# A change to a kernel

A Trainium2 kernel in Tile. Each change is traced through the code before it is run; then its result is given, and at the end why.

## The inputs

From the reference program:

~~~python
D_MODEL = 2048
BATCH = 1
SEQ = 512
DEPTH = 1
DEC_BATCH = 1
DEC_SEQ = 256
PAST_LEN = 128
SSM_WIDTH = 1024
SSM_GROUP = 16
SSM_GROUPS = SSM_WIDTH // SSM_GROUP
SSM_STATE = 64
ATT_HEADS = 4
ATT_HEAD_DIM = 128
ATT_V_DIM = 2 * ATT_HEAD_DIM
ATT_QK_WIDTH = ATT_HEADS * 2 * ATT_HEAD_DIM
ATT_WIDTH = ATT_HEADS * ATT_V_DIM
Q_BLOCK = 128
NUM_BUCKETS = 32
MAX_DISTANCE = 128
PLE_DIM = 256
IN_WIDTH = 2 * SSM_WIDTH + 2 * ATT_QK_WIDTH + 2 * ATT_WIDTH + 2 * D_MODEL
EPS = 1e-6
kernel_name = "hybrid_s5_diffattn_encoder"
_first_inputs = setup_inputs
_narrow_inputs = setup_inputs
~~~

The reference program's inputs, by name, type and shape:

~~~text
x_prompt: float32 [1, 512, 2048]
x_sample: float32 [1, 256, 2048]
p_prompt: float32 [1, 1, 512, 256]
p_sample: float32 [1, 1, 256, 256]
rel_bias: float32 [32, 4]
norm_g: float32 [1, 2048]
w_in: float32 [1, 2048, 10240]
ssm_lambda_re: float32 [1, 2, 64, 64]
ssm_lambda_im: float32 [1, 2, 64, 64]
ssm_log_dt: float32 [1, 2, 64]
ssm_b_re: float32 [1, 2, 64, 64, 16]
ssm_b_im: float32 [1, 2, 64, 64, 16]
ssm_c_re: float32 [1, 2, 64, 16, 64]
ssm_c_im: float32 [1, 2, 64, 16, 64]
ssm_d: float32 [1, 1024]
glu_w: float32 [1, 1024, 1024]
glu_b: float32 [1, 1024]
lam_q1: float32 [1, 128]
lam_k1: float32 [1, 128]
lam_q2: float32 [1, 128]
lam_k2: float32 [1, 128]
subln_g: float32 [1, 256]
w_branch_s: float32 [1, 1024, 2048]
w_branch_a: float32 [1, 1024, 2048]
w_out: float32 [1, 2048, 2048]
ple_norm_g: float32 [1, 2048]
ple_gate_w: float32 [1, 2048, 2048]
ple_proj_w: float32 [1, 256, 2048]
final_g: float32 [2048]
~~~

## The kernel

This version passes the check below. Parts that the changes do not touch are left out, as marked.

~~~python
from collections import deque
from contextlib import ExitStack
import numpy as np
import concourse.bass as bass
from concourse import mybir
F32 = mybir.dt.float32
F32R = mybir.dt.float32r
I32 = mybir.dt.int32
AF = mybir.ActivationFunctionType
ALU = mybir.AluOpType
T = 768
NT = 6
HT = 384
D = 2048
EPS = 1e-6
G = 64
FB = 11
S5_PACE = 0.75
IDLE, MPS, ID2 = 5, 2, 2
CONSTS = (("ident", 128), ("norm_g", 16), ("mask16", 16), ("ssm_d", 8), ("final_g", 16), ("glu_b", 8), ("subg", 2),
          ("ple_g", 16), ("lamv", 4))
SEQS = ((0, 64), (64, 32))
class Lane:
    def __init__(self):
        self.q = deque()
    def add(self, gen):
        self.q.append(gen)
    def adv(self, part):
        while self.q:
            try:
                next(self.q[0])
                return
            except StopIteration:
                self.q.popleft()
                if part == "P":
                    return
def build(tc, d, dbg=None):
    nc = tc.nc
    es = ExitStack()
    with es:
        es.enter_context(tc.manual_schedule())
        _build(tc, nc, d, es, dbg)
def _build(tc, nc, d, es, dbg):
    SB = dict(reuse_waits="tile")
    cp = es.enter_context(tc.tile_pool(name="const", bufs=1, side="right"))
    wp = es.enter_context(tc.tile_pool(name="wst", bufs=3, side="right"))
    rawp = es.enter_context(tc.tile_pool(name="raw", bufs=4, side="right"))
    ar = es.enter_context(tc.tile_pool(name="arena", bufs=1, side="right"))
    sm = es.enter_context(tc.tile_pool(name="small", bufs=4, side="right"))
    st_es = ExitStack()
    spool = {}
    def open_stage(n):
        st_es.close()
        spool["p"] = st_es.enter_context(tc.tile_pool(name="stage", bufs=n, side="right"))
    open_stage(4)
    qp_es = ExitStack()
    qpool = {}
    ps = es.enter_context(tc.tile_pool(name="ps", bufs=1, space=bass.MemoryType.PSUM))
    dr = es.enter_context(tc.tile_pool(name="dr", bufs=1, space=bass.MemoryType.DRAM))
    def act(out, in_, func=AF.Copy, **kw):
        return nc.scalar.activation(out=out, in_=in_, func=func, **kw)
    def tt(out, a, b, op):
        return nc.vector.tensor_tensor(out=out, in0=a, in1=b, op=op)
    def ts(out, a, s1, s2=None, op0=ALU.mult, op1=None):
        if op1 is None:
            return nc.vector.tensor_scalar(out=out, in0=a, scalar1=s1, scalar2=None, op0=op0)
        return nc.vector.tensor_scalar(out=out, in0=a, scalar1=s1, scalar2=s2, op0=op0, op1=op1)
    def stt(out, a, s, b, op0, op1):
        return nc.vector.scalar_tensor_tensor(out=out, in0=a, scalar=s, in1=b, op0=op0, op1=op1)
    def mm(out, lhsT, rhs, start, stop, **kw):
        return nc.tensor.matmul(out, lhsT, rhs, start=start, stop=stop, **kw)
    def bank(i, name):
        return ps.tile([128, 512], F32, tag=f"b{i}", name=name)
    def dma(out, in_):
        return nc.sync.dma_start(out=out, in_=in_)
    M, A_, S_ = ALU.mult, ALU.add, ALU.subtract
    def split(h, l, x):
        act(h, x)
        tt(l, x, h.bitcast(F32), S_)
    lanes = []
    slot = [0]
    pend = []
    def later(fn, n=1):
        pend.append((slot[0] + n, fn))
    pace = [0.5]
    open_ = [False, 0.0]
    def slot_e():
        if open_[0]:
            return
        open_[0] = True
        slot[0] += 1
        due = [f for s, f in pend if s <= slot[0]]
        pend[:] = [(s, f) for s, f in pend if s > slot[0]]
        for f in due:
            f()
        for ln in lanes:
            ln.adv("E")
    def slot_p():
        open_[1] += pace[0]
        if open_[1] >= 1:
            open_[0] = False
            open_[1] -= 1
            for ln in lanes:
                ln.adv("P")
    def flush():
        for _, f in pend:
            f()
        pend.clear()
    consts = cp.tile([128, sum(n for _, n in CONSTS)], F32, name="consts")
    def cload(name):
        lo = 0
        for k, n in CONSTS:
            if k == name:
                return consts[:, lo:lo + n]
            lo += n
# ... lines 116 to 123 left out
    mhalf = cp.tile([128, NT], F32, name="mhalf")
    nc.vector.memset(mhalf, -0.5)
    def rsqrt_mean(out, ss, n):
        m = sm.tile(list(ss.shape), F32, tag="rsm", name="rsm")
        ts(m, ss, 1.0 / n, EPS, M, A_)
        nc.gpsimd.tensor_tensor(out=out, in0=m, in1=mhalf[:, :ss.shape[1]], op=ALU.pow)
    def dram(name, shape):
        return dr.tile(list(shape), F32, name="d_" + name)
# ... lines 132 to 140 left out
    dk = dram("k", (1024, T))
    dqq = dram("qq", (1024, T))
    dv = dram("v", (4, 128, NT * 256))
    dz = dram("z", (1024, 240))
    dbias = dram("bias", (4, 128, 1024))
# ... lines 146 to 148 left out
    def next_banks(n):
        r = [(rot[0] + i) % rot[1] for i in range(n)]
        rot[0] = (rot[0] + n) % rot[1]
        return r
# ... lines 153 to 155 left out
    def wload(j, parts=1):
        if j < len(pieces):
            blk, pi = pieces[j]
            r = rawp.tile([128, 1024], F32, tag="raw", name=f"raw{j}")
            blk.load(r, pi) if isinstance(blk, Quad) else None
            for i in range(0 if isinstance(blk, Quad) else parts):
                c = slice(i * 1024 // parts, (i + 1) * 1024 // parts)
                dma(r[:, c], blk.pieces[pi][:, c])
            raws[j] = r
            nloaded[0] = j + 1
    def more():
        wload(nloaded[0])
    def wsplit(j, parts=1, also=()):
        if j < len(pieces):
            r = raws.pop(j)
            h = wp.tile([128, 1024], F32R, tag="wh", name=f"wh{j}")
            l = wp.tile([128, 1024], F32R, tag="wl", name=f"wl{j}")
            for i in range(parts):
                c = slice(i * 1024 // parts, (i + 1) * 1024 // parts)
                split(h[:, c], l[:, c], r[:, c])
                if also:
                    split(*also[i])
            halves[j] = (h, l)
    HALVES = ((0, HT), (HT, T))
    def diag(items, *stages):
        for i in range(len(items) + len(stages) - 1):
            for k, f in enumerate(stages):
                if 0 <= i - k < len(items):
                    f(*items[i - k])
    class Feat:
        def __init__(self, wname, blk, K, xs, evac, rngs=HALVES, pre=None, post=None):
            n = K // 8
            self.pieces = [d[wname][blk * n + i] for i in range(n)]
            self.K, self.xs, self.evac, self.rngs = K, xs, evac, rngs
            self.pre, self.post, self.wait = pre, post, 0
        def begin(self):
            self.acc = [bank(b, "acc")[:, :r[1] - r[0]] for b, r in zip(next_banks(len(self.rngs)), self.rngs)]
        def mms(self, pi, sub, wh, wl):
            xh, xl = self.xs
            for kk in range(2 * sub, 2 * sub + 2):
                k = pi * 8 + kk
                w = slice(kk * 128, kk * 128 + 128)
                for i, (ww, xx) in enumerate(((wl, xh), (wh, xl), (wh, xh))):
                    for acc, (lo, hi) in zip(self.acc, self.rngs):
                        mm(acc, ww[:, w], xx[k][:, lo:hi], start=(k == 0 and i == 0),
                           stop=(k == self.K - 1 and i == 2))
        def end(self):
            self.evac([(slice(*r), a) for a, r in zip(self.acc, self.rngs)])
    class Proj:
        def __init__(self, wname, i, xs, evac):
            self.pieces = [d[wname][i]]
            self.i, self.xs, self.evac = i, xs, evac
            self.pre = self.post = None
            self.wait = 0
        def begin(self):
            pass
        def mms(self, pi, sub, wh, wl):
            xh, xl = self.xs
            for b in (sub,):
                acc = [bank(i, "acc") for i in next_banks(2)]
                for k in range(2):
                    w = slice((2 * b + k) * 128, (2 * b + k + 1) * 128)
                    for i, (ww, xx) in enumerate(((wh, xh), (wl, xh), (wh, xl))):
                        for a, (lo, hi) in zip(acc, HALVES):
                            mm(a[:, :HT], ww[:, w], xx[k][:, lo:hi], start=(k == 0 and i == 0),
                               stop=(k == 1 and i == 2))
                self.evac(4 * self.i + b, acc)
        def end(self):
            pass
    class Tok:
        def __init__(self, wname, first, xs, evac, order=(0, 1, 2, 3)):
            self.pieces = [d[wname][first + i] for i in order]
            self.xs, self.evac, self.order = xs, evac, order
            self.pre = self.post = None
            self.wait = 0
        def begin(self):
            bks = [bank(b, "acc") for b in next_banks(3)]
            self.acc = [bks[i // 2][:, i % 2 * 256:i % 2 * 256 + 256] for i in range(NT)]
        def mms(self, pi, sub, wh, wl):
            xh, xl = self.xs
            for kk in (sub,):
                k = self.order[pi] * 4 + kk
                n = pi * 4 + kk
                w = slice(kk * 256, kk * 256 + 256)
                for t in range(NT):
                    tk = slice(t * 128, (t + 1) * 128)
                    for i, (xx, ww) in enumerate(((xh, wl), (xl, wh), (xh, wh))):
                        mm(self.acc[t], xx[k][:, tk], ww[:, w], start=(n == 0 and i == 0 and t % 2 == 0),
                           stop=(n == 15 and i == 2), skip_group_check=True)
        def end(self):
            self.evac(list(enumerate(self.acc)))
    def store(dst, st, add):
        if add:
            nc.gpsimd.dma_start(out=dst, in_=st, accum_op=A_)
        else:
            dma(dst, st)
    class Part:
        def __init__(self, wname, blk, half, xs, dst, add):
            self.pieces = [d[wname][blk * 2 + half]]
            self.half, self.xs, self.dst, self.add = half, xs, dst, add
            self.pre = self.post = None
            self.wait = 0
        def begin(self):
            self.acc = [bank(b, "acc")[:, :HT] for b in next_banks(2)]
        def mms(self, pi, sub, wh, wl):
            xh, xl = self.xs
            for kk in range(2 * sub, 2 * sub + 2):
                k = 8 * self.half + kk
                w = slice(kk * 128, kk * 128 + 128)
                for i, (ww, xx) in enumerate(((wl, xh), (wh, xl), (wh, xh))):
                    for acc, (lo, hi) in zip(self.acc, HALVES):
                        mm(acc, ww[:, w], xx[k][:, lo:hi], start=(kk == 0 and i == 0), stop=(kk == 7 and i == 2))
        def end(self):
            st = stg()
            for i in range(2):
                act(st[:, i * HT:(i + 1) * HT], self.acc[i])
            later(lambda: store(self.dst, st, self.add))
    qbanks = [0, 1, 2, 3]
    events = []
    prod = [0]
    def run_events(every=False):
        due = [f for n, f in events if every or n <= prod[0]]
        events[:] = [(n, f) for n, f in events if not (every or n <= prod[0])]
        for f in due:
            f()
    class Quad:
        def __init__(self, wname, blks, half, xs, ts_, dsts):
            self.pieces = [d[wname][b * 2 + half] for b in blks]
            self.half, self.xs, self.t, self.dsts = half, xs, ts_, dsts
            self.pre = self.post = None
            self.w = {}
        def load(self, r, pi):
            n1, n2 = self.pieces
            if pi == 0:
                dma(r, n1)
            else:
                dma(r[:, 0:512], n2[:, 512:1024])
                dma(r[:, 512:1024], n1[:, 0:512])
        def step(self, n, j):
# ... lines 295 to 297 left out
            def wtile(tag, pool=wp, dt=F32R):
                return pool.tile([128, 1024], dt, tag=tag, name=tag)
# ... lines 300 to 326 left out
        def begin(self):
            a, b, c, f = qbanks
            self.A, self.B, self.C = (bank(i, "acc")[:, :HT] for i in (a, b, c))
            qbanks[:] = [f, b, a, c]
        def product(self, n):
# ... lines 332 to 338 left out
            wh, wl = self.w[wn]
            for kk in range(4):
                h, l = self.t[mov, kk] if mov else (xh[o + k0 + kk], xl[o + k0 + kk])
                h, l = h[:, cols], l[:, cols]
                c = slice(kk * 128, kk * 128 + 128)
                for i, (ww, xx) in enumerate(((wl, h), (wh, l), (wh, h))):
                    mm(acc, ww[:, c], xx, start=bool(first and kk == 0 and i == 0), stop=(kk == 3 and i == 2),
                       skip_group_check=True)
            e = lambda k, f: events.append((prod[0] + k, f))
            lo, hi = slice(0, HT), slice(HT, T)
            if n == 0:
                def f():
                    self.o1 = stg()
                    act(self.o1[:, lo], self.A)
# ... lines 353 to 356 left out
                def f():
                    self.o2 = stg()
                    act(self.o2[:, lo], self.A, AF.Copy, scale=-1.0)
                e(1, f)
            elif n == 3:
                def f():
                    self.o3 = stg()
                    act(self.o3[:, hi], self.C)
# ... lines 365 to 367 left out
            elif n == 5:
                e(1, lambda: act(self.o3[:, lo], self.C))
                def f():
                    store(self.dsts[1], self.o3, self.half)
                    store(self.dsts[1], self.o2, True)
                e(2, f)
            else:
                e(1, lambda: act(self.o1[:, hi], self.A))
                e(2, lambda: store(self.dsts[0], self.o1, self.half))
    def slot_tile(tag, dt=F32R):
        return ar.tile([128, T], dt, tag=tag, name=tag)
    blocks = []
    stage = {}
    def stg():
        return spool["p"].tile([128, T], F32, tag="s", name="stg")
    R = cp.tile([128, T], F32, name="R")
    ones = cp.tile([128, 128], F32, name="ones")
    nc.vector.memset(ones, 1.0)
    def token_scale(acc, rs, pes_tag):
        yield
        sp = bank(6, "ssps")
        for t in range(NT):
            mm(sp[:, 2 * t:2 * t + 2], acc[:, t * 128:(t + 1) * 128], ones[:, 0:2], True, True)
        yield
# ... lines 392 to 406 left out
    rs_x = cp.tile([128, NT], F32, name="rs_x")
    ax_es = ExitStack()
    ax = ax_es.enter_context(tc.tile_pool(name="ax", bufs=1, side="left", **SB))
    praw = ax.tile([128, 2, T], F32, tag="xr", name="praw", bufs=4)
    ph = [ax.tile([128, T], F32R, name=f"ph{k}") for k in range(2)]
    pl = [ax.tile([128, T], F32R, name=f"pl{k}") for k in range(2)]
    xraw = {}
    def x_load(i):
        if i < 8:
            xraw[i] = ax.tile([128, 2, T], F32, tag="xr", name="xr", bufs=4)
            dma(xraw[i], d["xT"][:, 2 * i:2 * i + 2])
    def x_gen():
        sqs = []
        accs = [ax.tile([128, T], F32, name=f"sqa{i}") for i in range(2)]
        def add(k, sq):
            e = nc.vector if k % 2 else nc.gpsimd
            a = accs[k % 2]
            if k < 2:
                e.tensor_copy(out=a, in_=sq)
            else:
                e.tensor_tensor(out=a, in0=a, in1=sq, op=A_)
        for s in range(10):
# ... lines 429 to 438 left out
            if 0 < s < 9:
                for i in range(2):
                    k = 2 * s - 2 + i
                    sq = ax.tile([128, T], F32, tag="sq", name="sq", bufs=3)
# ... lines 443 to 454 left out
    def ev_pp(b, acc):
        s = ax.tile([128, T], F32, tag="pps", name="pps", bufs=6)
        act(s[:, :HT], acc[0][:, :HT])
        nc.vector.tensor_copy(out=s[:, HT:], in_=acc[1][:, :HT])
        later(lambda: dma(dpp[b * 128:(b + 1) * 128, :], s))
# ... lines 460 to 462 left out
    def ev_sx(b):
        def f(it):
            st = stg()
            o = st.rearrange("p (s k) -> p k s", s=8)
            v = lambda a: a.rearrange("p (k s) -> p k s", s=8)
            diag(it, lambda r, acc: tt(o[:, r.start // 8:r.stop // 8], v(acc), v(R[:, r]), M))
            def put():
                for g in range(8):
                    dma(dsx.rearrange("(s c) (g k) -> c s g k", c=16, k=96)[:, :, 8 * b + g, :],
                        st[16 * g:16 * g + 16].rearrange("p (s k) -> p s k", s=8))
            later(put)
        return f
    SX, SZ, Q_, K_, AZ, GS, GA = 0, 8, 16, 24, 32, 40, 56
    hx = (hh, hl)
    heads = set()
    PLAIN = (GA + 12, GA + 13, GA + 14, GA + 15)
    tx = {}
    def t_prep(p):
        raw = {}
# ... lines 482 to 490 left out
        def out(m, k, x):
            h, l = slot_tile(free.pop(0)), slot_tile(free.pop(0))
            act(h, x)
            tt(l, x, h.bitcast(F32), S_)
            tx[m, k] = h, l
# ... lines 496 to 514 left out
    def x_load2(ks):
        for k in ks:
            xraw2[k] = stg()
            dma(xraw2[k], d["xT"][:, 8 + k])
    def x_split2(ks):
        for k in ks:
            x, g = xraw2.pop(k), norm_g[:, 8 + k:9 + k]
            hh[8 + k], hl[8 + k] = slot_tile(f"a{k}"), slot_tile(f"a{16 + k}")
            act(hh[8 + k], x, AF.Copy, scale=g)
            stt(hl[8 + k], x, g, hh[8 + k].bitcast(F32), M, S_)
# ... lines 525 to 539 left out
            def put():
                for i in range(2):
                    dma(dv[h][:, i * T:(i + 1) * T], st[i])
# ... lines 543 to 546 left out
    def rows(blk):
        for dst, first, n in ((dsz, SZ, 8), (dqq, Q_, 8), (dk, K_, 8), (daz, AZ, 8), (dgs, GS, 16), (dga, GA, 16)):
            if first <= blk < first + n:
                return dst[(blk - first) * 128:(blk - first + 1) * 128, :]
    def ev_raw(dst):
        def f(it):
            st = stg()
            for r, acc in it:
                act(st[:, r], acc)
            later(lambda: dma(dst, st))
        return f
# ... lines 558 to 585 left out
    end_b2 = len(blocks)
    s5c = {}
    def s5_params(sp):
        pes = ExitStack()
        pp = pes.enter_context(tc.tile_pool(name="prep", bufs=1, side="left", **SB))
        F = [128, G]
        def t_(name, shape=F, dt=F32):
            return pp.tile(list(shape), dt, name="p_" + name)
# ... lines 594 to 648 left out
        PI = 3.1415925
# ... lines 650 to 664 left out
        den, d2, nr, kr, ki = t_("den"), t_("d2"), t_("nr"), sp.tile(F, F32, name="kr"), sp.tile(F, F32, name="ki")
# ... lines 666 to 692 left out
        a8r = sp.tile([128, 2, G], F32, name="a8r")
        a8i = sp.tile([128, 2, G], F32, name="a8i")
# ... lines 695 to 698 left out
        tw = sp.tile([128, 2, G, 8], F32, name="tw")
        tq = sp.tile([128, 2, G, 8], F32, name="tq")
# ... lines 701 to 710 left out
        for h in range(4):
            bb = [bank(4, "bb"), bank(5, "bb")] if h % 2 == 0 else [bank(6, "bb"), bank(7, "bb")]
            yield
            for i in range(2):
                mm(bb[i], rb[:, h], oh[:, i * 512:(i + 1) * 512], True, True)
            yield
            o = pp.tile([128, 1024], F32, tag="bo", name="bo", bufs=2)
# ... lines 718 to 723 left out
        yield
        pes.close()
    def s5_half(hf, sp):
        tw, tq, kr, ki = (s5c[k] for k in ("tw", "tq", "kr", "ki"))
        GB = 32 * hf
        St = sp.tile([128, 96, 2, 32], F32, tag="st", name="st")
        us = {}
        def load_u(b):
            if b < 8:
                us[b] = sp.tile([128, 4, 96], F32, tag="u", name="u", bufs=3)
                g = (GB + 4 * b) * 96
                dma(us[b].rearrange("p g k -> p (g k)"), dsx[:, g:g + 384])
# ... lines 736 to 739 left out
        ip = ies.enter_context(tc.tile_pool(name="s5in", bufs=1, side="left", **SB))
        bds = []
        for i in range(2):
            bd = ip.tile([128, 2, 4, 32], F32, name=f"bd{i}")
# ... lines 744 to 746 left out
        def load_bc(b):
            if b < 8:
                bcs[b] = ip.tile([128, 4, 4, 16], F32, tag="bc", name="bc", bufs=2)
                dma(bcs[b], d["bc"][:, GB + 4 * b:GB + 4 * b + 4])
# ... lines 751 to 757 left out
        def flat(a):
            return a.rearrange("p g s c -> p g (s c)")
        def tmp2():
            return (ip.tile([128, 4, 8, 16], F32, tag="t1", name="t1"),
                    ip.tile([128, 4, 8, 16], F32, tag="t2", name="t2"))
# ... lines 763 to 782 left out
        def bbar(b):
            g = slice(GB + 4 * b, GB + 4 * b + 4)
            KR = kr[:, g].unsqueeze(2).to_broadcast(R4)
            KI = ki[:, g].unsqueeze(2).to_broadcast(R4)
            bc = bcs[b]
            BR, BI = bc[:, :, 0], bc[:, :, 1]
            bb = ip.tile([128, 2, 4, 16], F32, tag="bb", name="bb")
            u1 = ip.tile(R4, F32, tag="u1", name="u1")
            u2 = ip.tile(R4, F32, tag="u2", name="u2")
# ... lines 792 to 794 left out
            u1 = ip.tile(R4, F32, tag="u1", name="u1")
            u2 = ip.tile(R4, F32, tag="u2", name="u2")
# ... lines 797 to 803 left out
        def put_states(vps, b):
            gs = slice(4 * b, 4 * b + 4)
            for c0, n in SEQS:
                for x in range(2):
                    v = vps[x][:, :HT].rearrange("p (g k) -> p k g", g=4)
                    act(St[0:64, c0 + 1:c0 + n, x, gs], v[0:64, c0:c0 + n - 1])
                    hi, lo = c0 + n - 1, c0
                    act(St[64:128, c0 + 1:c0 + n, x, gs], v[64:128, hi:lo:-1])
        NB = 8
# ... lines 813 to 815 left out
        for b in range(NB + 1):
            if b > 0:
                wt = ip.tile([128, 2, 4, 128], F32, tag="wt", name="wt")
                for x in range(2):
                    act(wt[:, x].rearrange("p g n -> p (g n)"), ctx["wps"][x])
                q = ctx["q"]
                cprod(b - 1, ctx["c"], tq, q, 1, True)
                later(lambda q=q, b=b: dma(dq[hf * 8 + b - 1], q.rearrange("p x g s -> p (x g s)")))
                load_bc(b + 1)
            load_u(b + 1)
            yield
            if b > 0:
                vps = [bank(4, "vps"), bank(5, "vps")]
                for x in range(2):
                    for g in range(4):
                        mm(vps[x][:, g * 96:(g + 1) * 96], wt[:, x, g], us[b - 1][:, g], True, True)
            yield
            if b > 0:
                put_states(vps, b - 1)
            if b < NB:
                w = ip.tile([128, 2, 4, 128], F32, tag="w", name="w")
# ... lines 837 to 846 left out
            if b > 0:
                if (b - 1) % 2 == 0:
                    ctx["kf"] = ip.tile([128, 2, 8, 16], F32, tag="kf", name="kf")
# ... lines 850 to 856 left out
            zp = None
            if b > 0 and b % 2 == 0:
                zp = bank(7, "zp")
                for x in range(2):
# ... lines 861 to 863 left out
            if zp is not None:
                g8 = 4 * hf + b // 2 - 1
                z = ip.tile([128, 15, 16], F32, tag="z", name="z")
# ... lines 867 to 883 left out
            if b < NB:
                q = ctx["q"] = ip.tile([128, 2, 4, 128], F32, tag="q", name="q", bufs=2)
# ... lines 886 to 889 left out
            yield
        ies.close()
        oes = ExitStack()
        op = oes.enter_context(tc.tile_pool(name="s5out", bufs=2, side="left", **SB))
        dz_v = dz.rearrange("(g c) z -> c g z", c=16)
        tps, qs = {}, {}
        def load_q(b):
            if b < NB:
                qs[b] = op.tile([128, 2, 4, 128], F32, tag="q", name="q")
                dma(qs[b].rearrange("p x g s -> p (x g s)"), dq[hf * 8 + b])
        def load_t(i):
            if i < NB:
                tps[i] = op.tile([128, 4, 128], F32, tag="tp", name="tp")
                g = slice(GB + 4 * i, GB + 4 * i + 4)
                for s in range(8):
                    dma(tps[i][16 * s:16 * s + 16], dz_v[:, g, (7 - s) * 16:(7 - s) * 16 + 128])
        a8r = s5c["a8r"][:, :, GB:GB + 32]
        a8i = s5c["a8i"][:, :, GB:GB + 32]
        for m in range(1, 64):
            if m < 32:
# ... lines 910 to 912 left out
                t1 = op.tile(sh, F32, tag="s1", name="s1")
                t2 = op.tile(sh, F32, tag="s2", name="s2")
# ... lines 915 to 919 left out
            else:
                prev, cur = St[:, m - 1], St[:, m]
                sh = [128, 2, 32]
                t1 = op.tile(sh, F32, tag="s1", name="s1")
                t2 = op.tile(sh, F32, tag="s2", name="s2")
# ... lines 925 to 942 left out
        for b in range(NB + 1):
            if prevy is not None:
                pb, yps = prevy
                if pb % 2 == 0:
                    Y = op.tile([128, 8, 96], F32, tag="y", name="y")
# ... lines 948 to 950 left out
                    def st(Y=Y, g0=GB + 4 * pb - 4):
                        for t in range(8):
                            dma(dyr_v[t][:, g0:g0 + 8, :], Y[16 * t:16 * t + 16])
                    later(st)
            if b < NB:
                sb = op.tile([128, 4, 2, 96], F32, tag="sb", name="sb")
# ... lines 957 to 965 left out
            if b < NB:
                yps = [bank(4 + b % 2 * 2 + i, "yps") for i in range(2)]
                tp, q = tps[b], qs.pop(b)
                for gp in range(2):
                    for j in range(3):
                        for i in range(2):
                            g = 2 * gp + i
                            o = yps[i][:, gp * 96:(gp + 1) * 96]
                            if j == 0:
                                mm(o, tp[:, g], us[b][:, g], True, False)
                            else:
                                mm(o, q[:, j - 1, g], sb[:, g, j - 1], False, j == 2)
# ... lines 978 to 981 left out
        yield
        oes.close()
    done = set()
    def s5_all():
        ses = ExitStack()
        sp = ses.enter_context(tc.tile_pool(name="s5", bufs=1, side="left", **SB))
        yield from s5_params(sp)
        while "sx0" not in done:
            yield
            yield
        yield from s5_half(0, sp)
        while "sx1" not in done:
            yield
            yield
        yield from s5_half(1, sp)
        ses.close()
        done.add("s5")
    def gelu():
        ges = ExitStack()
        gp = ges.enter_context(tc.tile_pool(name="gelu", bufs=3, side="left", **SB))
        yz = {}
        def g_load(b):
            if b < 8:
                yz[b] = gp.tile([128, T], F32, tag="y", name="y"), gp.tile([128, T], F32, tag="z", name="z")
                dma(yz[b][0], dyr[b * 128:(b + 1) * 128, :])
                dma(yz[b][1], dsz[b * 128:(b + 1) * 128, :])
# ... lines 1008 to 1010 left out
        for b in range(8):
            y, z = yz.pop(b)
            p = gp.tile([128, T], F32, tag="p", name="p")
            yn = gp.tile([128, T], F32, tag="yn", name="yn")
# ... lines 1015 to 1035 left out
            def st(r=slice(b * 128, b * 128 + 128), yn=yn, z=z):
                dma(dy[r, :], yn)
                dma(dysz[r, :], z)
# ... lines 1039 to 1044 left out
        yield
        ges.close()
    att = {}
    att_es = ExitStack()
    def open_att():
        if "p" not in att:
            att["p"] = att_es.enter_context(tc.tile_pool(name="att", bufs=1, side="left", **SB))
    def atile(tag, shape=(128, T), dt=F32R, bufs=1):
        return att["p"].tile(list(shape), dt, tag=tag, name=tag, bufs=bufs)
    lamv = cload("lamv")
    nlam = cp.tile([128, 1], F32, name="nlam")
    subg8 = cp.tile([128, 2], F32, name="subg8")
    def lam_gen():
        pr = sm.tile([128, 2], F32, tag="lam", name="lampr")
        tt(pr, lamv[:, 0:2], lamv[:, 2:4], M)
        ts(subg8, subg, 0.8)
        yield
        lp = bank(7, "lamps")
        mm(lp[:, 0:2], ones, pr, True, True)
        yield
        e = sm.tile([128, 2], F32, tag="lam", name="lame")
        act(e, lp[:, 0:2], AF.Exp)
        tt(nlam, e[:, 1:2], e[:, 0:1], S_)
        ts(nlam, nlam, -(0.8 - 0.6), None, A_)
        yield
        yield
    def attention():
        open_att()
        while 0 not in heads:
            yield
            yield
        for h in range(4):
            while h not in heads:
                yield
                yield
            yield from att_head(h)
    def att_head(h):
        rw = atile("raw", (128, 2, T), F32)
        dma(rw.rearrange("p a t -> p (a t)"), dv[h])
        tb = atile("tb", (128, 896), F32)
        b0 = dbias[h]
        skew = bass.AP(tensor=b0.tensor, offset=b0.offset + 127, ap=[[1023, 128], [1, 896]])
        dma(tb, skew)
        yield
        yield
        yield
        yield
        vh, vl = atile("vh", (128, NT, 256)), atile("vl", (128, NT, 256))
        f = rw.rearrange("p a t -> p (a t)").rearrange("p (t e) -> p t e", t=NT)
        act(vh, f)
        yield
        yield
        tt(vl, f, vh.bitcast(F32), S_)
        kk, qq = [], []
        for n, src, to in (("k", dk, kk), ("q", dqq, qq)):
            rw = atile("raw", (128, 2, T), F32)
            for c in range(2):
# ... lines 1102 to 1108 left out
                    stt(rw[:, c], rw[:, c], 128.0 ** -0.5, R, M, M)
                else:
                    tt(rw[:, c], rw[:, c], R, M)
            yield
            yield
            for c in range(2):
                to.append((atile(f"{n}h{c}"), atile(f"{n}l{c}")))
                act(to[c][0], rw[:, c])
            yield
            yield
            for c in range(2):
                tt(to[c][1], rw[:, c], to[c][0].bitcast(F32), S_)
        S, P_, SU, W, O, N_ = {}, {}, {}, {}, {}, {}
        def geo(u):
            return (0, 4, 384 - 128 * u) if u < 4 else (512, 2, 384 - 128 * (u - 4))
        def scores(u):
            ko, nk, bo = geo(u)
            n = nk * 128
            S[u] = [bank(4, "s0"), bank(5, "s1")]
            qs = slice(u * 128, (u + 1) * 128)
            for c in range(2):
                (qh, ql), (kh, kl) = qq[c], kk[c]
                ks = slice(ko, ko + n)
                mm(S[u][c][:, :n], qh[:, qs], kl[:, ks], True, False)
                mm(S[u][c][:, :n], ql[:, qs], kh[:, ks], False, False)
                mm(S[u][c][:, :n], qh[:, qs], kh[:, ks], False, True)
        def soft1(u):
            ko, nk, bo = geo(u)
            n = nk * 128
            p = atile("p", (128, 2, 512), F32, bufs=2)
            mx = sm.tile([128, 2], F32, tag="mx", name="mx")
            for c in range(2):
                nc.vector.tensor_tensor_reduce(
                    out=p[:, c, :n], in0=S[u][c][:, :n], in1=tb[:, bo:bo + n], scale=1.0, scalar=-3.0e38,
                    op0=ALU.add, op1=ALU.max, accum_out=mx[:, c:c + 1])
            ts(mx, mx, -1.0)
            P_[u], SU[u] = p, mx
        def expo(u):
            n = geo(u)[1] * 128
            p, mx = P_[u], SU[u]
            su = sm.tile([128, 2], F32, tag="su", name="su")
            for c in range(2):
                act(p[:, c, :n], p[:, c, :n], AF.Exp, bias=mx[:, c:c + 1], accum_out=su[:, c:c + 1])
            SU[u] = su
        def soft2(u):
            n = geo(u)[1] * 128
            p, su = P_[u], SU[u]
            r = sm.tile([128, 2], F32, tag="r", name="r")
            s1 = sm.tile([128, 1], F32, tag="s1", name="s1")
            nc.vector.reciprocal(out=r, in_=su)
            stt(s1, r[:, 1:2], nlam, su[:, 0:1], M, M)
            stt(p[:, 0, :n], p[:, 1, :n], s1, p[:, 0, :n], M, A_)
            SU[u] = r
        def wt_pe(u):
            nk = geo(u)[1]
            W[u] = bank(6, "wt")
            for i in range(nk):
                nc.tensor.transpose(W[u][:, i * 128:(i + 1) * 128], P_[u][:, 0, i * 128:(i + 1) * 128], ident)
        def wt_split(u):
            n = geo(u)[1] * 128
            wh, wl = atile("wth", (128, 512)), atile("wtl", (128, 512))
            split(wh[:, :n], wl[:, :n], W[u][:, :n])
            W[u] = (wh, wl)
        def pv(u):
            ko, nk, _ = geo(u)
            O[u] = bank(7, "o")
            wh, wl = W[u]
            for i in range(nk):
                w = slice(i * 128, (i + 1) * 128)
                t = ko // 128 + i
                mm(O[u][:, :256], wh[:, w], vl[:, t], i == 0, False)
                mm(O[u][:, :256], wl[:, w], vh[:, t], False, False)
                mm(O[u][:, :256], wh[:, w], vh[:, t], False, i == nk - 1)
        def osq(u):
            on = N_[u] = atile("on", (128, 256), F32, bufs=2)
            ss = sm.tile([128, 1], F32, tag="oss", name="oss")
            act(on, O[u][:, :256], AF.Square, scale=SU[u][:, 0:1], accum_out=ss)
            W[u] = ss
        def ors(u):
            rs = sm.tile([128, 1], F32, tag="ors", name="ors")
            rsqrt_mean(rs, W[u], 256)
            W[u] = rs
        def ors2(u):
            tt(W[u], W[u], SU[u][:, 0:1], M)
        def ocopy(u):
            act(N_[u], O[u][:, :256], AF.Copy, scale=W[u])
        def ot_pe(u):
            O[u] = bank(4, "ot")
            for e in range(2):
                nc.tensor.transpose(O[u][:, e * 128:(e + 1) * 128], N_[u][:, e * 128:(e + 1) * 128], ident)
        def ot_out(u):
            ot = atile("ot", (128, 2, 128), F32)
            for e in range(2):
                act(ot[:, e], O[u][:, e * 128:(e + 1) * 128], AF.Copy, scale=subg8[:, e:e + 1])
            dst = do[h * 256:(h + 1) * 256, u * 128:(u + 1) * 128].rearrange("(e p) t -> p e t", p=128)
            later(lambda: dma(dst, ot))
        plan_e = {0: soft1, 1: expo, 2: soft2, 3: wt_split, 5: osq, 6: ors, 7: ors2, 8: ocopy, 10: ot_out}
        plan_p = {-1: scores, 2: wt_pe, 4: pv, 9: ot_pe}
        for m in range(-1, 4 * NT + 8):
            for plan in (plan_e, plan_p):
                for k in sorted(plan, reverse=True):
                    if (m - k) % 4 == 0 and 0 <= (m - k) // 4 < NT:
                        plan[k]((m - k) // 4)
                yield
    yh, yl, y2h, y2l = {}, {}, {}, {}
    yraw = {}
    def y_load():
        for k in range(8):
            yraw[k] = slot_tile(f"a{(8, 24)[k // 4] + k % 4}", F32)
            dma(yraw[k], dy[k * 128:(k + 1) * 128, :])
    def y_split(ks):
        for k in ks:
            yh[k], yl[k] = slot_tile(f"a{k}"), slot_tile(f"a{16 + k}")
            split(yh[k], yl[k], yraw.pop(k))
    def ld_stage(key, src):
        def f():
            stage[key] = stg()
            dma(stage[key], src)
        return f
    def ev_glu(b):
        def f(it):
            st, z = stg(), stage.pop(("ysz", b))
            y2h[b], y2l[b] = slot_tile(f"a{8 + b}"), slot_tile(f"a{24 + b}")
            diag(it, lambda r, acc: act(st[:, r], acc, AF.Sigmoid, bias=glu_b[:, b:b + 1]),
                 lambda r, acc: tt(st[:, r], st[:, r], z[:, r], M),
                 lambda r, acc: act(y2h[b][:, r], st[:, r]),
                 lambda r, acc: tt(y2l[b][:, r], st[:, r], y2h[b][:, r].bitcast(F32), S_))
        return f
    for b in range(8):
        blocks.append(Feat("glu_w", b, 8, (yh, yl), ev_glu(b),
                           pre=ld_stage(("ysz", b), dysz[b * 128:(b + 1) * 128, :])))
    end_c = len(blocks)
    oh_, ol_, tsb, mh, ml, gas = {}, {}, {}, {}, {}, {}
    ypool = {}
    y_es = ExitStack()
    def ytile(i, dt=F32R):
        return ypool["p"].tile([128, T], dt, tag=f"y{i}", name=f"y{i}")
    def o_prep():
        for k in range(8):
            o, z = ytile(16 + k % 4, F32), ytile(20 + k % 4, F32)
            dma(o, do[k * 128:(k + 1) * 128, :])
            dma(z, daz[k * 128:(k + 1) * 128, :])
            yield
            yield
            yield
            yield
            tt(z, z, R, M)
            tt(o, o, z, M)
            act(z, z, AF.Sigmoid)
            tt(o, o, z, M)
            oh_[k], ol_[k] = ytile(k), ytile(8 + k)
            split(oh_[k], ol_[k], o)
            yield
            yield
    def ld_gate(key, src):
        def f():
            g = stage[key] = stg()
            dma(g, src)
            def gate():
                tt(g, g, R, M)
                act(g, g, AF.Sigmoid)
            later(gate, 2)
        return f
    TS = [f"a{i}" for i in range(8)] + [f"a{i}" for i in range(16, 24)]
    def ev_ds(b):
        def f(it):
            tsb[b] = slot_tile(TS[b], F32)
            g = stage.pop(("gs", b))
            diag(it, lambda r, acc: tt(tsb[b][:, r], acc, g[:, r], M))
        return f
    def m_tile(b):
        if b < 8:
            return slot_tile(f"a{8 + b}"), slot_tile(f"a{24 + b}")
        if b < 12:
            return ytile(16 + b - 8), ytile(20 + b - 8)
        return slot_tile(TS[b - 12]), slot_tile(TS[b - 8])
    def ev_da(b):
        def f(it):
            mh[b], ml[b] = m_tile(b)
            g = stage.pop(("ga", b))
            diag(it, lambda r, acc: tt(g[:, r], acc, g[:, r], M),
                 lambda r, acc: tt(g[:, r], g[:, r], tsb[b][:, r], A_),
                 lambda r, acc: act(mh[b][:, r], g[:, r]),
                 lambda r, acc: tt(ml[b][:, r], g[:, r], mh[b][:, r].bitcast(F32), S_))
        return f
# ... lines 1294 to 1296 left out
    for b in range(16):
        blocks.append(Feat("w_a", b, 8, (oh_, ol_), ev_da(b),
                           pre=ld_gate(("ga", b), dga[b * 128:(b + 1) * 128, :])))
    end_d = len(blocks)
    ht, nh, nl = {}, {}, {}
    ef = {}
    rs_h = cp.tile([128, NT], F32, name="rs_h")
    rs_o = cp.tile([128, NT], F32, name="rs_o")
    def sum_squares(name, b, r, sq):
        if b == 0:
            nc.vector.tensor_copy(out=ef[name][:, r], in_=sq[:, r])
        else:
            tt(ef[name][:, r], ef[name][:, r], sq[:, r], A_)
    def hn_split(k):
        if k < 4:
            nh[k], nl[k] = slot_tile(TS[8 + k]), slot_tile(TS[12 + k])
        else:
            nh[k], nl[k] = m_tile(k - 4)
        act(nh[k], ht[k], AF.Copy, scale=ple_g[:, k:k + 1])
        stt(nl[k], ht[k], ple_g[:, k:k + 1], nh[k].bitcast(F32), M, S_)
    def ev_e(b):
        def f(it):
            h = ht[b] = ytile(b, F32)
            x = stage.pop(("x", b))
            diag(it, lambda r, acc: tt(h[:, r], acc, x[:, r], A_),
                 lambda r, acc: act(x[:, r], h[:, r], AF.Square),
                 lambda r, acc: sum_squares("sqh", b, r, x))
            if b < 4:
                later(lambda: hn_split(b), 2)
        return f
# ... lines 1327 to 1329 left out
    def hn_gen():
        for ks in ((4, 5, 6, 7), (8, 9, 10, 11), (12, 13), (14, 15)):
            for k in ks:
                hn_split(k)
            if ks[0] == 14:
                lane.add(token_scale(ef["sqh"], rs_h, "h"))
            yield
            yield
    PRO, SAM = ((0, 512),), ((512, T),)
    def ev_f(b):
        def f(it):
            h, p, st = ht[b], stage.pop(("pp", b)), stg()
            def add():
                diag(it, lambda r, acc: tt(st[:, r], st[:, r], p[:, r], M),
                     lambda r, acc: tt(h[:, r], h[:, r], st[:, r], A_),
                     lambda r, acc: act(p[:, r], h[:, r], AF.Square),
                     lambda r, acc: act(h[:, r], h[:, r], AF.Copy, scale=final_g[:, b:b + 1]))
            diag(it, lambda r, acc: tt(st[:, r], acc, R[:, r], M),
                 lambda r, acc: act(st[:, r], st[:, r], AF.Sigmoid))
            later(add, 1)
            later(lambda: diag(it, lambda r, acc: sum_squares("sqo", b, r, p)), 2)
        return f
    def f_block(b, rngs, post=None):
        lo, hi = rngs[0][0], rngs[-1][1]
        def pre():
            t = stage["pp", b] = stg()
            dma(t[:, lo:hi], dpp[b * 128:(b + 1) * 128, lo:hi])
        return Feat("ple_g_w", b, 16, (nh, nl), ev_f(b), rngs=rngs, pre=pre, post=post)
    def out_prompt():
# ... lines 1359 to 1363 left out
        for t in range(4):
            mm(sp[:, 2 * t:2 * t + 2], ef["sqo"][:, t * 128:(t + 1) * 128], ones[:, 0:2], True, True)
        yield
        rsqrt_mean(rs_o[:, 0:4], sp[:, 0:8].rearrange("p (t x) -> p t x", x=2)[:, :, 0], D)
# ... lines 1368 to 1388 left out
    for b in range(FB, 16):
        blocks.append(f_block(b, PRO, post=(lambda: lane.add(out_prompt())) if b == 15 else None))
    for b in range(FB, 16):
        blocks.append(f_block(b, SAM))
    def out_sample():
        tps = {}
        def tr(t, i, bs, bk=None):
            if (t, i) not in tps:
                tps[t, i] = bank(bk, "otp")
            for b in bs:
                nc.tensor.transpose(tps[t, i][:, b % 4 * 128:b % 4 * 128 + 128],
                                    ht[b][:, 512 + t * 128:640 + t * 128], ident)
# ... lines 1401 to 1406 left out
        for t in range(2):
            o = 512 + t * 128
            mm(sp[:, 2 * t:2 * t + 2], ef["sqo"][:, o:o + 128], ones[:, 0:2], True, True)
        rsqrt_mean(rs_o[:, 4:6], sp[:, 0:4].rearrange("p (t x) -> p t x", x=2)[:, :, 0], D)
        tr(0, 3, (15,))
# ... lines 1412 to 1423 left out
    def quad_of(j):
        return j < len(pieces) and isinstance(pieces[j][0], Quad)
    def ahead(j):
        if j > ahead_of[0]:
            ahead_of[0] = j
            while nloaded[0] < min(j + (6 if quad_of(j + 1) else 5), len(pieces)):
                more()
            if j + 2 < len(pieces) and not quad_of(j + 2) and not quad_of(j + 1):
                wsplit(j + 2)
    def hook(j, n):
        for f in hooks.pop((j, n), ()):
            f()
    def run_quad(blk, j):
        nxt = pieces[j + 2][0] if quad_of(j + 2) else None
        blk.begin()
        for n in range(7):
            prod[0] += 1
            hook(j, n)
            run_events()
            if n == 0:
                if "s2" not in blk.w:
                    blk.step("s2h", j)
                blk.step("s4", j)
# ... lines 1447 to 1458 left out
        ahead_of[0] = j + 1
    def run_blocks(lo, hi):
        j = start_of[lo]
        while j < start_of[hi]:
            blk, pi = pieces[j]
            if isinstance(blk, Quad):
                run_quad(blk, j)
                j += 2
                continue
            if pi == 0:
                if blk.pre:
                    blk.pre()
                blk.begin()
            ahead(j)
            wh, wl = halves.pop(j)
            for sub in range(4):
                prod[0] += 1
                hook(j, sub)
                run_events()
                if quad_of(j + 1):
                    for st in (("a22", "sum"), ("x",), (), ("s2", "y"))[sub]:
                        pieces[j + 1][0].step(st, j + 1)
                slot_e()
                blk.mms(pi, sub, wh, wl)
                slot_p()
            if blk in early:
                ahead(j + 1)
            if pi == len(blk.pieces) - 1:
                if blk.wait:
                    later(blk.end, blk.wait)
                else:
                    blk.end()
                if blk.post:
                    blk.post()
            j += 1
# ... lines 1494 to 1498 left out
    start_of.append(len(pieces))
    def drain():
        run_events(True)
        open_[:] = [False, 0.0]
        while lane.q or lane2.q or lane3.q:
            slot_e()
            open_[1] = 1.0
            slot_p()
        open_[:] = [False, 0.0]
    lane, lane2, lane3 = Lane(), Lane(), Lane()
    lanes += [lane, lane2, lane3]
    act(mhalf[:, 0:1], mhalf[:, 0:1])
    wload(0, 2)
# ... lines 1512 to 1522 left out
    wsplit(1)
    lane.add(x_gen())
    lane.add(s5_all())
    run_blocks(0, end_p)
    j = start_of[first_k0]
    hooks[j, 0] = [lambda: lane2.add(t_prep(0))]
    lane.add(lam_gen())
    pace[0] = S5_PACE
    run_blocks(end_p, first_k0)
    while "s5" not in done:
        slot_e()
        slot_p()
    qpool["p"] = qp_es.enter_context(tc.tile_pool(name="quad", bufs=2, side="right"))
    lane.add(gelu())
    j = start_of[last_k0]
    hooks[j - 1, 0] = [lambda: lane2.add(t_prep(1))]
    hooks[j, 0] = [lambda: x_load2(range(2))]
    hooks[j, 3] = [lambda: x_split2(range(2)), lambda: x_load2(range(2, 5))]
    hooks[j + 1, 0] = [lambda: x_split2(range(2, 5)), lambda: x_load2(range(5, 8))]
    hooks[j + 1, 2] = [lambda: x_split2(range(5, 8))]
    run_blocks(first_k0, last_k0 - 1)
    lane.add(attention())
    run_blocks(last_k0 - 1, first_h2)
    pace[0] = 1.0
    j = start_of[end_b2]
    hooks[j - 2, 5] = [y_load]
    hooks[j - 2, 6] = [lambda: y_split(range(4))]
    hooks[j, 0] = [lambda: y_split(range(4, 8))]
    run_blocks(first_h2, end_b2)
    drain()
    att_es.close()
    flush()
    qp_es.close()
    open_stage(3)
    pace[0] = 0.5
    ypool["p"] = y_es.enter_context(tc.tile_pool(name="y", bufs=1, side="left", **SB))
    lane.add(o_prep())
    run_blocks(end_b2, end_d)
    drain()
    ef["sqh"] = R
    early.update(blocks[end_e + FB:])
    hooks[start_of[end_e] - 1, 0] = [lambda: lane2.add(hn_gen())]
    run_blocks(end_d, end_e)
    ef["sqo"] = slot_tile(TS[0], F32)
    blocks[end_e].wait = 2
    run_blocks(end_e, len(blocks))
    drain()
    flush()
    out_sample()
    for n, t in (("sx", dsx), ("sz", dsz), ("az", daz), ("gs", dgs), ("ga", dga), ("y", dy), ("ysz", dysz),
                 ("bias", dbias), ("o", do)):
        if dbg and n in dbg:
            dma(dbg[n], t)
    y_es.close()
    st_es.close()
def _bucket(rel):
    n = abs(rel)
    b = n if n < 8 else 8 + sum(n >= c for c in (12, 16, 23, 32, 46, 64, 91))
    return b + (16 if rel > 0 else 0)
def layout(i):
    c = np.ascontiguousarray
    i = {k: np.asarray(v) for k, v in i.items()}
    def feat(w):
        K, N = w.shape
        return c(w.reshape(K // 1024, 8, 128, N // 128, 128).transpose(3, 0, 2, 1, 4).reshape(-1, 128, 1024))
    def tok(w, n):
        K, N = w.shape
        kp = 1024 // n
        return c(w.reshape(K // (128 * kp), kp, 128, N // n, n).transpose(3, 0, 2, 1, 4).reshape(-1, 128, 1024))
    def col(v):
        return c(v.reshape(-1, 128).T)
# ... lines 1594 to 1600 left out
    consts = {
        "ident": np.eye(128, dtype=np.float32),
        "norm_g": col(i["norm_g"][0]),
        "mask16": np.tile(np.eye(16, dtype=np.float32), (8, 1)),
# ... lines 1605 to 1630 left out
OUTS = {"ypT": (D, 512), "ys": (256, D)}
def outputs(r):
    return np.ascontiguousarray(r["ypT"].T).reshape(1, 512, D), r["ys"].reshape(1, 256, D)
def kernel(**inputs):
    import concourse.bacc as bacc
    import concourse.tile as tile
    from concourse.bass_utils import run_bass_kernel_spmd
    nc = bacc.Bacc("TRN2", target_bir_lowering=False, num_devices=1, dynamic_dma_scratch_size=1024)
    arrays = {"in_" + k: a for k, a in layout(inputs).items()}
    d = {k[3:]: nc.dram_tensor(k, a.shape, mybir.dt.from_np(a.dtype), kind="ExternalInput").ap()
         for k, a in arrays.items()}
    for n, shape in OUTS.items():
        d[n] = nc.dram_tensor("out_" + n, shape, F32, kind="ExternalOutput").ap()
# ... lines 1644 to 1648 left out
~~~

## The check

Each version is built for the chip and then run in the instruction-level simulator with its race detector on. The run must end, and the outputs must be finite and agree with the reference within bounds. A version can fail by a data race, a semaphore race, a deadlock, NaN or inf, wrong values, a read of memory that it has not written, or a refusal by the build. The simulator fills memory that was never written with NaN and refuses most reads of bytes that still belong to an earlier tile. Tile gives a tile its slot at its first write; tiles of one tag take their slots in the order in which the code first writes them, while other ready work may be reordered; a deadlock over slots is found when the kernel is built. The race detector takes semaphore waits and drains, with what follows from them, as order. Queue order serves between TensorE's matmuls and transposes, except in the row-tile case below; on another engine it does not order a compute instruction's write after an earlier compute instruction's read, whatever the distance. It also counts as data races, when nothing orders them, two engines on one PSUM bank and 32-partition quadrant, reads included; two matmuls from different row tiles of one tiling mode into one bank and quadrant; and two Pool instructions in which different Q7 cores both read or both write the same 16 partitions, the cores being counted from each operand's start partition. A wait on an engine's compute instruction covers its earlier compute instructions. Most reads of SBUF or PSUM bytes last written under another tensor's name are refused, padding included.

## Change 1, to the kernel above

~~~diff
--- before.py
+++ after.py
@@ -15,7 +15,7 @@
 EPS = 1e-6
 G = 64
 FB = 11
-S5_PACE = 0.75
+S5_PACE = 0.78
 IDLE, MPS, ID2 = 5, 2, 2
 CONSTS = (("ident", 128), ("norm_g", 16), ("mask16", 16), ("ssm_d", 8), ("final_g", 16), ("glu_b", 8), ("subg", 2),
           ("ple_g", 16), ("lamv", 4))
@@ -1070,15 +1070,18 @@
         yield
     def attention():
         open_att()
-        while 0 not in heads:
-            yield
-            yield
+        lane2.add(att_prep(0))
         for h in range(4):
-            while h not in heads:
+            while ("kq", h) not in att:
                 yield
                 yield
-            yield from att_head(h)
-    def att_head(h):
+            yield from att_head(h, *att["kq", h])
+        att_es.close()
+        att["closed"] = True
+    def att_prep(h):
+        while h not in heads:
+            yield
+            yield
         rw = atile("raw", (128, 2, T), F32)
         dma(rw.rearrange("p a t -> p (a t)"), dv[h])
         tb = atile("tb", (128, 896), F32)
@@ -1118,6 +1121,10 @@
             yield
             for c in range(2):
                 tt(to[c][1], rw[:, c], to[c][0].bitcast(F32), S_)
+        yield
+        yield
+        att["kq", h] = tb, vh, vl, kk, qq
+    def att_head(h, tb, vh, vl, kk, qq):
         S, P_, SU, W, O, N_ = {}, {}, {}, {}, {}, {}
         def geo(u):
             return (0, 4, 384 - 128 * u) if u < 4 else (512, 2, 384 - 128 * (u - 4))
@@ -1205,6 +1212,8 @@
         plan_e = {0: soft1, 1: expo, 2: soft2, 3: wt_split, 5: osq, 6: ors, 7: ors2, 8: ocopy, 10: ot_out}
         plan_p = {-1: scores, 2: wt_pe, 4: pv, 9: ot_pe}
         for m in range(-1, 4 * NT + 8):
+            if m == 4 * NT - 2 and h < 3:
+                lane2.add(att_prep(h + 1))
             for plan in (plan_e, plan_p):
                 for k in sorted(plan, reverse=True):
                     if (m - k) % 4 == 0 and 0 <= (m - k) // 4 < NT:
@@ -1244,6 +1253,7 @@
     def ytile(i, dt=F32R):
         return ypool["p"].tile([128, T], dt, tag=f"y{i}", name=f"y{i}")
     def o_prep():
+        ypool["p"] = y_es.enter_context(tc.tile_pool(name="y", bufs=1, side="left", **SB))
         for k in range(8):
             o, z = ytile(16 + k % 4, F32), ytile(20 + k % 4, F32)
             dma(o, do[k * 128:(k + 1) * 128, :])
@@ -1549,16 +1559,16 @@
     hooks[j - 2, 6] = [lambda: y_split(range(4))]
     hooks[j, 0] = [lambda: y_split(range(4, 8))]
     run_blocks(first_h2, end_b2)
-    drain()
-    att_es.close()
+    run_events(True)
     flush()
     qp_es.close()
     open_stage(3)
+    lane.add(o_prep())
+    run_blocks(end_b2, end_c)
     pace[0] = 0.5
-    ypool["p"] = y_es.enter_context(tc.tile_pool(name="y", bufs=1, side="left", **SB))
-    lane.add(o_prep())
-    run_blocks(end_b2, end_d)
+    run_blocks(end_c, end_c + 16)
     drain()
+    run_blocks(end_c + 16, end_d)
     ef["sqh"] = R
     early.update(blocks[end_e + FB:])
     hooks[start_of[end_e] - 1, 0] = [lambda: lane2.add(hn_gen())]
~~~

### Trace

1. The hunks, in the diff's order.
- `S5_PACE` goes from 0.75 to 0.78: the rate of P slots.
- `attention` queues `att_prep(0)` on `lane2`, waits for `("kq", h)` in `att`, and closes `att_es` itself.
- `att_prep` takes over the head's loads and splits: tags raw, tb, vh, vl and the k/q halves, all `bufs=1`.
- Two yields and the publication of `att["kq", h]` are added. `att_head` receives the tiles as arguments.
- At `m == 4 * NT - 2` (22), `att_prep(h + 1)` is queued.
- `o_prep` opens the "y" pool.
- The drain before the glu blocks goes. `run_events(True)` and `flush()` remain, and a drain comes after `end_c + 16`.

2. Pace. `open_[1] += pace[0]` with 0.78 yields P after one call of `slot_p`, or at most after two. The lanes keep the E, P alternation, because `slot_e` returns while `open_[0]` is set. The S5 lane guards its reads of `dsx` with `"sx0" not in done` and `"sx1" not in done`, and the main loop with `"s5" not in done`. None of them depends on the number 0.75. This closes on those loops.

3. Who writes what `att_head` reads? `tb, vh, vl, kk, qq` are written in `att_prep`, and the key is set after the last `tt(to[c][1], ...)` and two more yields. `attention` polls by pairs of yields, so `att_head` still starts on an E slot. The key `("kq", h)` does not meet "p". The Python names exist before the first read, and the tiles are the same objects, so Tile sees the dependencies.

4. Could `att_prep(0)` stand before `t_prep(1)` on `lane2` and hold it up? The hook at `(start_of[last_k0] - 1, 0)` adds `t_prep(1)`. `attention` is added to the lane just before `run_blocks(last_k0 - 1, ...)`. In `run_blocks` the line `hook(j, sub)` precedes `slot_e()`, so with a one-piece block at `last_k0 - 1` the hook adds `t_prep(1)` first. The block's type is in left-out lines, so this rests on that reading.

5. Early preparation against the old head, with NT = 6. The old head's remaining reads are: `scores(5)` at P19 (k, q), `soft1(5)` at E20 (tb), and `pv(5)` at m = 4·5 + 4, which is P24 (vh, vl). The lane order is `lane`, `lane2`, so with the next head in `heads` the first advance of `att_prep(h + 1)` falls in E22: the DMAs of raw and tb. The four yields are E22, P22, E23 and P23. The fifth advance is E24: `act(vh, f)`. Then `tt(vl, ...)` comes at E25. The k and q halves come later still.

6. So tb and the k/q halves are rewritten after their last traced reads, and vl at E25 after P24. But vh of head h+1 is first written at E24, one half-slot before `pv(5)` reads the old vh, with one buffer. Does that give wrong bytes? The new tile has its slot only after the release of the old, and the release depends on all accessors, `pv(5)` included. So the ACT instruction waits for TensorE. It is no overwrite and no race.

7. Does that wait close a cycle? `pv(5)` needs wth/wtl from `wt_split(5)` at E23, earlier on ACT and DVE. It needs bank 7, last read by `ocopy(4)` at m = 4·4 + 8 = 24, E24. `lane` runs before `lane2`, so `ocopy(4)` stands before `act(vh)` on ACT. Its scale comes from `ors2(4)` at E23. Nothing in `pv(5)` depends on ACT work after `act(vh)`.

8. Main matmuls between E24 and P24 stand before `pv(5)` on TensorE. A Feat or Part gets its weights from `wsplit(j + 2)`, two pieces earlier, and takes two banks in turn; a Quad gets them from `step` and takes three banks of `qbanks`. At pace 1.0 there is one sub in the window, at 0.78 at most two. A cycle would need a bank evacuated inside that window and reused there: a Tok taking three banks directly behind another could do so if E24 fell on its last sub. The order of those blocks and lines of `product` and `step` are left out. It is possible, not shown. The ordinary case is a short ACT stall.

9. Closing the att pool. The last `ot_out(5)` is at m = 30, E; its `later` DMA is due at the following E slot, m = 31, and `slot_e` runs due calls before the lanes. The loop ends after P31, and `att_es.close()` comes at the next E advance. All accesses are traced before the close. Head 3 queues no further `att_prep`.

10. The y pool. `o_prep` is behind `attention` in the same FIFO, so the "y" pool opens after att has closed, on the same side. It takes 24 tiles of 3072 B, as before, with att gone. `o_prep` reads `do` after every `ot` DMA has been traced, and DRAM tiles are tracked. The first `ytile` outside it is `m_tile(8)` in the w_a blocks, and the new `drain()` finishes `o_prep` first. The oh_/ol_ tiles are also complete then.

11. Right side: `run_events(True)` and `flush()` trace the last stores before `qp_es.close()` and `open_stage(3)`, in stack order. Attention takes no `stg` tile. Attention's banks 4 to 7 stand beside glu's `next_banks`, whose bound is left out; products ran beside attention before as well, and Tile orders any reuse of a bank.

12. Gates at pace 0.5 without the reset of `open_`: a leftover fraction shifts E from subs 0 and 2 to subs 1 and 3. Either way there are two E slots per one-piece block, and `later(gate, 2)` runs before `blk.end()`. The slots a0–a7 and a16–a23 of yh/yl are reused by `ev_ds` only after the glu blocks.

13. Weighing. The riskiest access is the new vh written at E24 before the old one's last read at P24; it would show as a slot deadlock at build if the wait closed a cycle. It is closed by the release that waits for all accessors and by `ocopy(4)` and `wt_split(5)` standing earlier on ACT. No read without a writer and no space growth was found. The forecast is a pass, with a deadlock as the main alternative.

Verdict before the run: it passes the check (chance of passing: 63 in 100).

### Result

The version passed the check. It also gave the right result on a Trainium2 chip.

## Why change 1 passed

A near version deadlocked:

~~~text
DeadlockException: Deadlock detected!
Tile vh_12705 (needed by I-12707, InstActivation from kernel.py::61) is waiting for a slot of tag 'vh' (without tag= or offset=, a tile's tag is its name) of pool 'att' (bufs=1); all of that tag's slots are held by vh_11739.
Tile raw_12729 (needed by I-12730, InstDMACopy from kernel.py::75) is waiting for a slot of tag 'raw' (without tag= or offset=, a tile's tag is its name) of pool 'att' (bufs=1); all of that tag's slots are held by raw_12634.
Tile o_12744 (needed by I-12745, InstMatmult from kernel.py::71) is waiting for a slot of tag 'b7' of pool 'ps' (bufs=1); all of that tag's slots are held by o_12616.
[cut]
~~~

From that version to this one:

~~~diff
--- before.py
+++ after.py
@@ -1213,5 +1213,5 @@
         plan_p = {-1: scores, 2: wt_pe, 4: pv, 9: ot_pe}
         for m in range(-1, 4 * NT + 8):
-            if m == 4 * NT - 3 and h < 3:
+            if m == 4 * NT - 2 and h < 3:
                 lane2.add(att_prep(h + 1))
             for plan in (plan_e, plan_p):
~~~

The risk is the single-buffered `vh`. `att_prep(h + 1)` writes the next head's `vh` while `pv(5)` of the current head still has to read the old one.

Queued at `m == 4 * NT - 2` (22), `att_prep` starts at E22, and its four yields put `act(vh, f)` at E24. `ocopy(4)` falls at m = 4·4 + 8 = 24, the same E slot. `lanes += [lane, lane2, lane3]` places it earlier on ACT, so bank 7 is released, `pv(5)` runs at P24 and the old `vh` is freed.

At `m == 4 * NT - 3` (21), `act(vh, f)` moves to E23, ahead of `ocopy(4)`. The message shows the cycle: I-12707 needs the `vh` slot, and I-12745, likely the first matmul of `pv(5)`, needs `b7`, held by o_12616. The only remaining reader, `ocopy(4)`, stands behind I-12707 on ACT. The `raw` line likely follows from it: raw_12634 waits to be read by that same blocked ACT copy.

The deciding rule comes from the code and the message: under `manual_schedule()`, whatever the release of a slot's old tile still needs from an engine, other slots' evacuations included, must be traced on that engine before its instruction that waits for the slot. The earlier kernel traced a whole head before the next one's `act(vh, f)`.

The trace in hindsight. The forecast was right. Steps 5 to 7 decided it: `act(vh)` at E24, `pv(5)` at P24, and "`lane` runs before `lane2`, so `ocopy(4)` stands before `act(vh)` on ACT". Recounted, these hold; Of the two ACT instructions named in step 13, only `ocopy(4)` separates the versions, since `wt_split(5)` at E23 precedes `act(vh)` in the near version too. Step 4 rested on an unseen block type. Step 8 left a bank cycle open because of left-out block order, `product` and `step`; the build settles that none closes in this version. The chip run gave the right result as well.

To carry over. When preparation for the next head is moved under the current one with `bufs=1` tiles, place the first rewriting instruction on its engine's traced order and check that everything the old tile's last reader needs, PSUM bank evacuations included, stands ahead of it there.
